# A change to a kernel

A Trainium2 kernel in raw Bass. Each change is traced through the code before it is run; then its result is given, and at the end why.

## The inputs

From the reference program:

~~~python
D_MODEL = 1024
BATCH = 1
SEQ = 256
DEPTH = 2
DEC_BATCH = 8
DEC_SEQ = 4
PAST_LEN = 1024
PAGE_SIZE = 128
HEAD_DIM = 64
ROT_DIM = HEAD_DIM // 4
ROPE_THETA = 500000.0
EPS = 1e-6
BLK = 128
NEG = -1e30
H_A = 8
Q_LORA = 384
KV_LORA = 256
NOPE_A = 64
ROPE_A = 32
V_A = 64
MLA_SCALE = (NOPE_A + ROPE_A) ** -0.5
H_B = 8
DIL_PATTERNS = ((128, 1), (512, 4), (2048, 16))
B_WINDOW = 2048
H_C = 16
KV_C = 4
C_WINDOW = 128
F_DENSE = 2816
N_EXPERTS = 8
TOP_K = 2
F_EXPERT = 3584
N_AB = (DEPTH + 1) // 2
N_C = DEPTH // 2
OFF_KV = Q_LORA
OFF_KR = Q_LORA + KV_LORA
OFF_B = Q_LORA + KV_LORA + ROPE_A
D_IN_AB = OFF_B + 3 * H_B * HEAD_DIM
D_CAT_AB = H_A * V_A + H_B * HEAD_DIM
D_QKV_C = (H_C + 2 * KV_C) * HEAD_DIM
kernel_name = 'hybrid_mla_dilated_swa_sink_moe_step'
F32 = jnp.float32
~~~

The reference program's inputs, by name, type and shape:

~~~text
x_prompt: float32 [1, 256, 1024]
x_sample: float32 [8, 4, 1024]
c_prompt: float32 [1, 1024]
c_sample: float32 [8, 1024]
cache_mla_ckv: float32 [1, 80, 128, 256]
cache_mla_krope: float32 [1, 80, 128, 32]
cache_b_k: float32 [1, 8, 1024, 8, 64]
cache_b_v: float32 [1, 8, 1024, 8, 64]
cache_c_k: float32 [1, 8, 128, 4, 64]
cache_c_v: float32 [1, 8, 128, 4, 64]
page_table: int32 [8, 8]
w_ada: float32 [2, 1024, 6144]
b_ada: float32 [2, 6144]
g_pre_mix: float32 [2, 1024]
g_post_mix: float32 [2, 1024]
g_pre_ffn: float32 [2, 1024]
g_post_ffn: float32 [2, 1024]
w_in_ab: float32 [1, 1024, 2208]
g_q_a: float32 [1, 384]
w_q_b: float32 [1, 384, 768]
g_kv_a: float32 [1, 256]
w_kv_b: float32 [1, 256, 8, 128]
w_out_ab: float32 [1, 1024, 1024]
w_ffd_in: float32 [1, 1024, 5632]
w_ffd_out: float32 [1, 2816, 1024]
w_qkv_c: float32 [1, 1024, 1536]
sinks_c: float32 [1, 16]
w_out_c: float32 [1, 1024, 1024]
w_router: float32 [1, 1024, 8]
b_router: float32 [1, 8]
w_moe_in: float32 [1, 8, 1024, 7168]
w_moe_out: float32 [1, 8, 3584, 1024]
~~~

## The kernel

This version passes the check below. Parts that the changes do not touch are left out, as marked.

~~~python
from contextlib import ExitStack
import numpy as np
import concourse.bass as bass
from concourse import mybir
F32 = mybir.dt.float32
I32 = mybir.dt.int32
U32 = mybir.dt.uint32
ALU = mybir.AluOpType
ACT = mybir.ActivationFunctionType
AX_X = mybir.AxisListType.X
D, P, KD = 1024, 128, 8
NTP, NB, TS = 256, 8, 4
NS = NB * TS
NT = NTP + NS
TILES = [(0, 128), (128, 128), (256, 32)]
# ... lines 16 to 19 left out
FD, NE, FE = 2816, 8, 3584
NFD, NFE = FD // P, FE // P
# ... lines 22 to 26 left out
MLA_SCALE = float(NOPE + RA) ** -0.5
HD_SCALE = float(HD) ** -0.5
EPS, NEG = 1e-6, -1e30
THETA = 500000.0
NARROW, EXTRA = 64, 16
# ... lines 32 to 37 stand in the diff
NMSLOT = 7
MIX = 14336
TAIL = NMSLOT * SLOT
BCOLS = 5 * 128
C_ID, C_ONE, C_UP, C_IC, C_I8 = 0, 128, 256, 384, 384 + PICK
C_RA = C_I8 + 8
C_RB = C_RA + 3 * 64
C_CM = C_RB + 3 * 32
C_EPS = C_CM + 128
NCST = C_EPS + 1
M_A, M_B, M_C, M_SB, M_NA, M_NB = 0, 384, 768, 1152, 1152 + BCOLS, 1152 + BCOLS + 256
# ... lines 49 to 90 left out
GROUPS = ("B", "A", "B", "A")
# ... lines 92 to 126 left out
    at, slot, before, arrived, total = {}, {}, {}, {}, [0] * NSLOT
    holds = [None] * NSLOT
    for n, (kind, j, dmas) in enumerate(plan):
        i = n if n < NSLOT else min(range(NSLOT), key=lambda i: done[holds[i]])
        before[n] = None if n < NSLOT else at[holds[i]]
# ... lines 132 to 145 left out
def build(nc, t_in, t_out):
    plan, at, slot, before, arrived = ring_plan()
# ... lines 148 to 155 left out
    with ctx:
        def sb(name, shape, dt=F32):
            return ctx.enter_context(nc.sbuf_tensor(name, shape, dt))
        def sem(name):
            return ctx.enter_context(nc.semaphore(name))
# ... lines 161 to 163 left out
        xT = sb("xT", [P, KD, NT])
        work = sb("work", [P, 3 * KD * NT])
        z = sb("z", [P, 6624])
        o_or_q = sb("o_or_q", [P, KD * NT])
# ... lines 168 to 170 left out
        coef = sb("coef", [P, 4, KD, 9])
        cst = sb("cst", [P, NCST])
# ... lines 173 to 185 left out
        ss = sb("ss", [P, 3, 6])
        hT = work[:, 0:2304].rearrange("p (k n) -> p k n", k=KD)
        fT = work[:, 2304:4608].rearrange("p (k n) -> p k n", k=KD)
        sq = work[:, 4608:6912].rearrange("p (k n) -> p k n", k=KD)
# ... lines 190 to 240 left out
        def wslot(c):
            n = slots[c % NMSLOT]
            return big[:, n * SLOT:n * SLOT + SLOT]
        act_a = z[:, 0:FCH * 256].rearrange("p (j n) -> p j n", j=FCH)
# ... lines 245 to 259 stand in the diff
        E_BANK = ((0, 1, 2, 1), (3, 1, 2, 1))
        G_BANK = (0, 1, 2)
# ... lines 262 to 265 left out
        gate = rt[:, 84:96].rearrange("p (t n) -> p t n", t=3)
        oh = rt[:, 96:144].rearrange("p (w t n) -> p w t n", w=2, t=3)
        mask = rt[:, 144:168].rearrange("p (t n) -> p t n", t=3)
        gates = rt[:, 168:195].rearrange("p (n t) -> p n t", t=3)
        posm = rt[:, 195:222].rearrange("p (n t) -> p n t", t=3)
        cur = rt[:, 222:228].rearrange("p (w t) -> p w t", w=2)
# ... lines 272 to 274 left out
        passes_i = rt[:, 267:268].bitcast(I32)
        silu_d = z[:, 22 * NT:23 * NT]
        ps = ctx.enter_context(nc.psum_tensor("ps", [P, 8 * 512], F32))
        def bank(i, n=512, at_=0, rows=P):
            return ps[0:rows, 512 * i + at_:512 * i + at_ + n]
        ident = cst[:, C_ID:C_ID + 128]
# ... lines 281 to 288 left out
        sq_done, sq_added, stat_done, std_done = sem("squares_done"), sem("squares_added"), sem("sums_done"), sem("std_done")
        h_part, h_done, x_upd = sem("h_before_shift"), sem("h_done"), sem("x_updated")
# ... lines 291 to 308 left out
        y_tp, y_cp, s_out = sem("y_transposed"), sem("y_copied"), sem("stored")
        s_out0 = sem("stored_layer0")
        s_out1 = sem("stored_layer1")
        chain_v = sem("vector_chain")
        htok_tp, htok_cp, lg_done, lg_cp = sem("htok_transposed"), sem("htok_copied"), sem("logits_done"), sem("logits_copied")
        ge_done, msk_done, pos_done, pass_rdy = sem("gate_exp_done"), sem("route_masks_done"), sem("positions_done"), sem("passes_ready")
        e_gu, e_si, e_act = sem("e_gate_up_done"), sem("e_silu_done"), sem("e_act_done")
# ... lines 316 to 328 stand in the diff
        s_tp, s_pcA, s_pcV = sem("group_probs_transposed"), sem("group_probsT_copied_act"), sem("group_probsT_copied_vec")
        s_pv, s_o, s_oc = sem("group_values_used"), sem("group_rows_done"), sem("group_rows_copied")
# ... lines 331 to 376 left out
            return copy(kcT_c[:, i, :, :], bank(b, 256).rearrange("p (j n) -> p j n", j=2))
        def copy_fill(copy, s, i, f, n):
# ... lines 379 to 384 stand in the diff
        for kind, j, _n in plan:
            g = j // 3
            used.append({
# ... lines 388 to 397 left out
        def _(sp):
# ... lines 399 to 415 left out
            def put(kind, j):
# ... lines 417 to 421 left out
                if kind == "in_ab":
                    c0, w = ((0, 384), (384, 288), (672, 512), (1184, 512), (1696, 512))[j]
# ... lines 424 to 478 left out
            def expert_loads(it, e):
# ... lines 480 to 495 left out
                for q in range(FCH):
# ... lines 497 to 499 left out
                    else:
                        sp.wait_ge(e_g, FCH * it + (j + 1))
                    put_out(q)
            def pass_body(it0):
                with sp.Fori(0, NE) as e:
                    expert_loads(it0 + e, e)
# ... lines 506 to 509 left out
            sp.wait_ge(pass_rdy, 1)
            npass = sp.value_load(passes_i[0:1, :], min_val=1, max_val=MAXPASS)
# ... lines 512 to 517 stand in the diff
            gp.dma_start(ptab[:, :], t_in["page_table"].rearrange("b g -> (b g)").rearrange("(a n) -> a n", a=1)).then_inc(s_pt, 16)
            gp.dma_start(gqkv[:, 0:QL], t_in["g_q_a"].broadcast_to([P, QL])).then_inc(s_ld, 16)
            gp.dma_start(gqkv[:, QL:QL + KV], t_in["g_kv_a"].broadcast_to([P, KV])).then_inc(s_ld, 16)
            gp.dma_start(sinks[:, :], t_in["sinks_c"].broadcast_to([P, HC])).then_inc(s_ld, 16)
            gp.dma_start(brout[:, :], t_in["b_router"].broadcast_to([P, NE])).then_inc(s_ld, 16)
            with nc.allow_non_contiguous_dma(reason="64 single values"):
                gp.dma_start(sinkr[:, :], t_in["sinks_c"].rearrange("a (h o) -> h a o", o=1).broadcast_to([HC, TS, 1])).then_inc(s_ld, 16)
            gp.dma_start(wrout[:, :, :], t_in["w_router"][0].rearrange("(k p) e -> p k e", p=P)).then_inc(s_ld, 16)
            gp.dma_start(kvb[:, :, :], t_in["w_kv_b"][0].rearrange("(c p) h n -> p c (h n)", p=P)).then_inc(s_ld, 16)
            gp.dma_start(msk, t_in["msk"][:, :]).then_inc(s_ld, 16)
            def store(dst, src, s):
                gp.dma_start(dst, src).then_inc(s, 16)
# ... lines 530 to 543 left out
            for g in range(2):
                if g:
                    gp.wait_ge(k_used, KT_AT[2])
                with gp.Fori(0, 4) as b:
                    for i in range(NPG):
                        page = gp.value_load(ptab[0:1, bass.ds(NPG * b + (4 * NPG * g + i), 1)], min_val=0, max_val=kr.shape[0] - 1)
                        gp.dma_start(krb[:, bass.ds(32 * b + 128 * i, 32)],
                                     kr[bass.ds(page, 1), :, :].rearrange("a s c -> (a s) c")).then_inc(s_kr, 16)
            gp.wait_ge(z_rdy, 11)
            gp.wait_ge(z_cp, 24)
            store(t_out["p_ck"][:, :], z_c[:, 1, 1024:1280], s_out1)
# ... lines 555 to 573 stand in the diff
            def landed(kind, j):
                pe.wait_ge(s_in[slot_of(kind, j)], arrived[at[(kind, j)]])
            def sums(n):
                if n % 2 or n == 0:
                    pe.wait_ge(sq_added, (n + 1) // 2 + 1)
                    mm(bank(7, NT), ones, sq[:, 0, :], start=True, stop=True).then_inc(stat_done, 1)
                    return
                for k in range(KD):
                    pe.wait_ge(sq_done, 8 * n + k + 1)
                    last = mm(bank(7, NT), ones, sq[:, k, :], start=(k == 0), stop=(k == KD - 1))
                last.then_inc(stat_done, 1)
# ... lines 585 to 1038 left out
            for t, (t0, n) in enumerate(TILES):
                for kk in range(2):
                    i = 2 * t + kk
                    if i >= 2:
                        pe.wait_ge(htok_cp, i - 1)
                    for k in range(4):
                        last = tp(bank(4 + i % 2, 128, 128 * k, n), hT[:, 4 * kk + k, t0:t0 + n], ident)
                    last.then_inc(htok_tp, 1)
            pe.wait_ge(msk_done, 1)
            for t in range(3):
                for tt in range(t + 1):
                    last = mm(bank(1, 8, 8 * t), cst[:, C_UP:C_UP + 128] if tt == t else ones, mask[:, tt, :],
                              start=(tt == 0), stop=(tt == t))
# ... lines 1052 to 1074 stand in the diff
                pe.wait_ge(e_act, NFE * it + (4 * j + 5))
                if j:
                    pe.wait_ge(e_tc, FCH * it + j)
# ... lines 1078 to 1080 left out
            def narrow_in(it, j, g, w):
                b = E_BANK[j % 2][0]
                if j >= 2 and g == 0:
                    pe.wait_ge(e_act, NFE * it + (4 * j - 3))
# ... lines 1085 to 1110 left out
            def ffn_in(it, cols):
                for j in range(FCH):
                    w = [wslot(2 * j + g).rearrange("p (k m) -> p k m", k=KD) for g in range(2)]
                    if cols:
                        weights_in(it, 2 * j)
                        weights_in(it, 2 * j + 1)
                        for i in range(4):
                            wide_in(it, j, i, w, cols)
                    else:
# ... lines 1120 to 1128 stand in the diff
                    w = wslot(q).rearrange("p (f m) -> p f m", f=4)
                    for i in range(4):
                        half, m = i // 2, i % 2
                        for d in range(2):
                            last = mm(ps[64 * d:64 * d + 64, 512 * 5:512 * 6], actT[:, q, 128 * m + 64 * half:128 * m + 64 * half + 64],
                                      w[:, i, 512 * d:512 * d + 512], start=(q == 0 and i == 0), stop=(q == FCH - 1 and i == 3))
# ... lines 1135 to 1215 stand in the diff
                        pe.br("first_done")
            def first_pass():
                pe.br_cond(**to_over(tokens_of(0), 0))
                for e in range(NE):
                    with nc.body(f"small{e}", valid_engines=[pe.engine]):
                        if e + 1 < NE:
                            tokens = tokens_of(e + 1)
                            ahead = pe.mark_branch_hint_location()
# ... lines 1224 to 1230 stand in the diff
                            pe.br("first_done").branch_hint(ahead)
                for e in range(NE):
                    with nc.body(f"over{e}", valid_engines=[pe.engine]):
# ... lines 1234 to 1236 left out
                for e in range(NE):
                    large(e, CAP, f"most{e}", f"past{e}")
                    if e + 1 < NE:
                        with nc.body(f"past{e}", valid_engines=[pe.engine]):
# ... lines 1241 to 1264 stand in the diff
                return nc.scalar.activation(out, in_, f, **kw)
            def fn_copy(out, in_):
                return fn(out, in_, ACT.Copy)
            def std(n):
                act.wait_ge(stat_done, n + 1)
                fn(rstd[:, :], bank(7, NT), ACT.Sqrt, scale=1.0 / D, bias=cst[:, C_EPS:C_EPS + 1]).then_inc(std_done, 1)
            def add_shift(n, l, w):
                for k in range(KD):
                    act.wait_ge(h_part, 9 * n + k + 2)
                    fn(hT[:, k, 0:NTP], hT[:, k, 0:NTP], ACT.Identity, bias=mod[:, l, 24 * w + k, 0:1]).then_inc(h_done, 1)
# ... lines 1275 to 1300 left out
            for j, w in enumerate((384, 288, 512, 512, 512)):
# ... lines 1302 to 1334 left out
                if j < 2:
                    act.wait_ge(z_cp, nz)
                    for t, (t0, n) in enumerate(TILES):
                        last = fn(ss[0:n, t, 2 + j:3 + j], ss[0:n, t, j:j + 1], ACT.Sqrt, scale=1.0 / (QL, KV)[j],
                                  bias=cst[0:n, C_EPS:C_EPS + 1])
# ... lines 1340 to 1417 left out
            def unit_out(u):
# ... lines 1419 to 1430 left out
                else:
                    for r in range(2):
                        for j in range(2):
                            c0 = 512 * out_bank(u) + 64 * j + 16 * (2 * j + r)
# ... lines 1435 to 1501 left out
            for j in range(3):
                for t, (t0, n) in enumerate(TILES):
# ... lines 1504 to 1520 left out
                    nz += 1
                    if nz - 15 <= NLATE:
# ... lines 1523 to 1528 stand in the diff
            act.wait_ge(s_out1, 4 * 16)
            for t, (t0, n) in enumerate(TILES):
                for kk in range(2):
                    i = 2 * t + kk
                    act.wait_ge(htok_tp, i + 1)
                    fn(htok[t][0:n, 512 * kk:512 * kk + 512], bank(4 + i % 2, 512, 0, n), ACT.Copy).then_inc(htok_cp, 1)
            act.wait_ge(lg_cp, 1)
            fn(gate[:, :, 1:2], gate[:, :, 0:1], ACT.Exp).then_inc(ge_done, 1)
            def gather_copy(idx):
# ... lines 1538 to 1587 stand in the diff
            nv = [0]
            def link(ins):
                nv[0] += 1
                ins.then_inc(chain_v, 1)
                dve.wait_ge(chain_v, nv[0])
            def sample(t, k0=0, k1=KD):
                return t[:, k0:k1, NTP:NT].rearrange("p k (b t) -> p k b t", t=TS)
            def per_batch(t):
                return t[:, :, 1:9].unsqueeze(3).broadcast_to([P, KD, NB, TS])
# ... lines 1597 to 1612 left out
            def add_square(n, k):
# ... lines 1614 to 1616 left out
                ins = V.tensor_tensor(sq[:, 0, :], sq[:, 0, :], sq[:, k, :], ALU.add)
# ... lines 1618 to 1621 left out
            def post_norm(n, m, w):
                g = coef[:, 2 * w + 1, :, :]
                for k in range(KD):
                    if m == 3:
                        dve.wait_ge(sq_done, 8 * n + k + 1)
                    else:
                        dve.wait_ge(f_cp, 8 * m + k + 1)
                    add_square(n, k)
                    V.tensor_scalar(fT[:, k, 0:NTP], fT[:, k, 0:NTP], g[:, k, 0:1], None, ALU.mult)
                    last = V.tensor_tensor(fT[:, k, NTP:NT].rearrange("p (b t) -> p b t", t=TS),
                                           fT[:, k, NTP:NT].rearrange("p (b t) -> p b t", t=TS),
                                           g[:, k, 1:9].unsqueeze(2).broadcast_to([P, NB, TS]), ALU.mult)
                link(last)
                dve.wait_ge(std_done, n + 1)
                link(V.reciprocal(rinv[:, :], rstd[:, :]))
                base = nv[0]
                def scaled(k):
                    nv[0] += 1
                    V.tensor_tensor(fT[:, k, :], fT[:, k, :], rinv[:, :], ALU.mult).then_inc(chain_v, 1)
                scaled(0)
                for k in range(KD):
                    if k + 1 < KD:
                        scaled(k + 1)
                    dve.wait_ge(chain_v, base + k + 1)
                    V.tensor_tensor(xT[:, k, :], xT[:, k, :], fT[:, k, :], ALU.add).then_inc(x_upd, 1)
# ... lines 1647 to 1782 left out
            def unit_max(u):
# ... lines 1784 to 1791 left out
                scale = MLA_SCALE if kind[0] == "A" else HD_SCALE
# ... lines 1793 to 1918 left out
            for p0, p1 in ((NS, 64), (64, P)):
                V.memset(o_or_q[p0:p1, 0:D], 0.0)
            V.memset(oh, 0.0)
# ... lines 1922 to 1930 stand in the diff
            link(last)
            for t, (t0, n) in enumerate(TILES):
# ... lines 1933 to 1945 left out
            link(last)
            V.tensor_tensor(mask, oh[:, 0, :, :], oh[:, 1, :, :], ALU.add).then_inc(msk_done, 1)
            dve.wait_ge(ge_done, 1)
# ... lines 1949 to 1958 stand in the diff
                                        op0=ALU.add, op1=ALU.mult))
            link(V.tensor_scalar(posm[:, 0:NE, :].rearrange("p n t -> p t n"), pm_t, -1.0, None, ALU.add))
            link(V.tensor_reduce(passes, bank(1, 8, 24), AX_X, ALU.max))
            for q in range(1, MAXPASS):
                V.tensor_scalar(cnt[:, q:q + 1], passes, float(CAP * q), None, ALU.is_gt)
            V.memset(cnt[:, MAXPASS:MAXPASS + 1], 1.0)
            link(V.memset(cnt[:, 0:1], 0.0))
# ... lines 1966 to 2039 stand in the diff
        "w_in_ab", "g_q_a", "w_q_b", "g_kv_a", "w_kv_b", "w_out_ab", "w_ffd_in", "w_ffd_out", "w_qkv_c", "sinks_c",
        "w_out_c", "w_router", "b_router", "w_moe_in", "w_moe_out"]
_OUTS = [("y_prompt", (NTP, D), (1, NTP, D)), ("y_sample", (NS, D), (NB, TS, D)),
# ... lines 2043 to 2048 left out
def kernel(**inputs):
# ... lines 2050 to 2052 left out
    arrays, t_in, t_out = {}, {}, {}
    cst, msk = shape_constants()
    for name, a in [(n, inputs[n]) for n in _INS] + [("cst", cst), ("msk", msk)]:
        a = np.ascontiguousarray(a)
        arrays[f"in_{name}"] = a
        t_in[name] = nc.dram_tensor(f"in_{name}", a.shape, mybir.dt.from_np(a.dtype), kind="ExternalInput").ap()
    for name, shape, _ in _OUTS:
        t_out[name] = nc.dram_tensor(f"out_{name}", shape, F32, kind="ExternalOutput").ap()
# ... lines 2061 to 2063 left out
~~~

## The check

Each version is built for the chip and then run in the instruction-level simulator with its race detector on. The run must end, and the outputs must be finite and agree with the reference within bounds. A version can fail by a data race, a semaphore race, a deadlock, NaN or inf, wrong values, a read of memory that it has not written, or a refusal by the build. The simulator fills memory that was never written with NaN and refuses most reads of bytes that still belong to an earlier tile.

## Change 1, to the kernel above

~~~diff
--- before.py
+++ after.py
@@ -32,6 +32,8 @@
 CAP = P + EXTRA
 MAXPASS = -(-NT // CAP)
 PICK = CAP + P
+ROWS = CAP * MAXPASS
+STORES = 7
 FCH = FE // 512
 SLOT = 4096
 NSLOT = 4
@@ -245,15 +247,26 @@
         act_b = z[:, FCH * 256:FCH * (256 + 3 * CAP)].rearrange("p (j i n) -> p j i n", j=FCH, i=3)
         a_at = FCH * (256 + 3 * CAP)
         actT = z[:, a_at:a_at + FCH * 256].rearrange("p (j n) -> p j n", j=FCH)
-        oeT = z[:, a_at:a_at + KD * CAP].rearrange("p (k n) -> p k n", k=KD)
         tail = big[:, TAIL:NSLOT * SLOT + MIX]
         hsel = tail[:, 0:KD * CAP].rearrange("p (k n) -> p k n", k=KD)
-        putT = [tail[:, KD * CAP:KD * CAP + NT], tail[0:EXTRA, KD * CAP + NT:KD * CAP + 2 * NT]]
+        place_at = KD * CAP
+        dprod = tail[:, place_at:place_at + 48].rearrange("p (w t n) -> p w t n", w=2, t=3)
+        dpos = tail[:, place_at + 48:place_at + 72].rearrange("p (t n) -> p t n", t=3)
+        destf = tail[:, place_at + 72:place_at + 78].rearrange("p (w t) -> p w t", w=2)
+        dest = tail[:, place_at + 80:place_at + 86].bitcast(I32)
+        offf = tail[0:1, place_at + 96:place_at + 136].rearrange("p (w n) -> p w n", w=5)
+        offs = tail[0:1, place_at + 144:place_at + 168].bitcast(I32)
         rt = tail[:, KD * CAP + 2 * NT:2048]
         sil = [gqkv[:, 0:256], gqkv[:, 256:512]]
-        otok = [work[:, 0:512], work[:, 512:1024], work[0:EXTRA, 1024:2048]]
-        rest_rows, rest_put = work[:, 1024:2048], tail[:, KD * CAP + NT:KD * CAP + 2 * NT]
-        gpl = work[:, 2 * D:2 * D + 2]
+        o_half = [work[:, 0:512], work[:, 512:1024]]
+        o_rest = work[:, 1024:1280]
+        zeros = work[:, 2304:3328]
+        xtk = work[:, 2304:3328]
+        post_last = o_or_q[:, D + 3 * PICK:D + 3 * PICK + KD * NS].rearrange("p (k n) -> p k n", k=KD)
+        xtk_rest = work[0:EXTRA, 3328:4352]
+        r_at = [[wslot(0)[:, 2048 * t + 1024 * w:2048 * t + 1024 * w + D] for w in range(2)] for t in range(2)]
+        r_at.append([wslot(1)[:, 1024 * w:1024 * w + D] for w in range(2)])
+        x_last, squares = wslot(1)[0:NS, 2048:3072], wslot(1)[:, 3072:4096]
         cnt_i = work[0:1, 2 * D + 8:2 * D + 16].bitcast(I32)
         htok = [work[:, 4608:4608 + D], work[:, 4608 + D:4608 + 2 * D], o_or_q[:, 0:D]]
         pick = o_or_q[:, D:D + 3 * PICK].rearrange("p (t n) -> p t n", t=3)
@@ -316,13 +329,14 @@
         e_in = [sem(f"expert_weights_in{i}") for i in range(NMSLOT)]
         e_g, e_o = sem("e_gate_weights_used"), sem("e_out_weights_used")
         e_t, e_tc = sem("e_act_turned"), sem("e_act_turned_copied")
-        e_oeA, e_oeV, e_tp = sem("e_outT_copied_act"), sem("e_outT_copied_vec"), sem("e_out_tokens_ready")
+        e_tok, e_st = sem("e_tokens_loaded"), sem("e_rows_stored")
+        s_zero, z_set, s_place = sem("rows_cleared"), sem("zeros_set"), sem("tokens_placed")
+        dest_rdy, off_rdy = sem("places_ready"), sem("store_offsets_ready")
+        s_back = [sem(f"rows_back{t}") for t in range(3)]
+        y_g, y_f, y_q, y_s, y_xs = (sem("y_first_scaled"), sem("y_mixed"), sem("y_squared"), sem("y_std"), sem("y_last_x_copied"))
         e_ocA, e_ocV = sem("e_out_copied_act"), sem("e_out_copied_vec")
-        e_cb, e_add = sem("combine_done"), sem("combine_added")
         e_pick, e_gat, e_gcpA, e_gcpV = sem("pick_ready"), sem("gathered"), sem("gather_copied_act"), sem("gather_copied_vec")
-        e_ptp, e_pcp = sem("put_transposed"), sem("put_copied")
         chain_e = sem("vector_chain_experts")
-        rest_zero = sem("rest_rows_cleared")
         k_used, s_kr = sem("key_tile_used"), sem("rope_keys_loaded")
         s_new, s_ncp = sem("new_token_scores_done"), sem("new_token_scores_copied")
         s_mx, s_ex, s_rl = sem("group_max_done"), sem("group_exp_done"), sem("group_sum_inverted")
@@ -379,6 +393,8 @@
             kb = kbuf[(KT_AT[s] + i) % 2]
             w = 128 if GROUPS[s] == "A" and f == 2 else 512
             return copy(kb[:, 512 * f:512 * f + w], bank(5 + n % 3, w))
+        xe = nc.dram_tensor("expert_tokens", ((NE + 1) * ROWS, D), F32, kind="Internal").ap()
+        ye = nc.dram_tensor("expert_rows", (NE * ROWS + P, D), F32, kind="Internal").ap()
         block = ctx.enter_context(nc.Block())
         unit_at = {unit: u for u, unit in enumerate(units)}
         used = []
@@ -512,6 +528,10 @@
             with sp.If(npass > 1):
                 with sp.Fori(1, npass) as p_:
                     pass_body(NE * p_)
+            for t, (t0, n) in enumerate(TILES):
+                sp.wait_ge(y_cp, t + 1)
+                out = t_out["y_prompt"][t0:t0 + n, :] if t < 2 else t_out["y_sample"][:, :]
+                sp.dma_start(out, r_at[t][1][0:n, :]).then_inc(s_out, 16)
         @block.gpsimd
         def _(gp):
             nc.gpsimd.memset(wukT[64:128, :, :], 0.0).then_inc(w_zero, 1)
@@ -555,19 +575,57 @@
             store(t_out["p_cv"][:, :], z_c[:, 1, 1280:1536], s_out1)
             store(t_out["s_ck"][:, :], z_c[0:NS, 2, 1024:1280], s_out1)
             store(t_out["s_cv"][:, :], z_c[0:NS, 2, 1280:1536], s_out1)
-            gp.wait_ge(htok_tp, 6)
-            gp.wait_ge(lg_done, 1)
-            nc.gpsimd.memset(rest_rows, 0.0)
-            nc.gpsimd.memset(rest_put, 0.0).then_inc(rest_zero, 1)
-            for kk in range(2):
-                cols = slice(512 * kk, 512 * kk + 512)
-                gp.wait_ge(y_cp, 3 * kk + 3)
-                for t in range(2):
-                    store(t_out["y_prompt"][128 * t:128 * t + 128, cols], htok[t][:, cols], s_out)
-                store(t_out["y_sample"][:, cols], htok[2][0:NS, cols], s_out)
+            nc.gpsimd.memset(zeros, 0.0).then_inc(z_set, 1)
+            gp.wait_ge(z_set, 1)
+            every = xe.rearrange("(r p) d -> p r d", p=96)
+            for i in range(0, 27, 9):
+                gp.dma_start(every[:, i:i + 9, :], zeros[0:96, :].unsqueeze(1).broadcast_to([96, 9, D])).then_inc(s_zero, 16)
+            gp.wait_ge(s_zero, 3 * 16)
+            def rows_at(i):
+                return bass.IndirectOffsetOnAxis(ap=i, axis=0)
+            gp.wait_ge(htok_cp, 6)
+            gp.wait_ge(dest_rdy, 1)
+            for t, (t0, n) in enumerate(TILES):
+                for w in range(2):
+                    gp.indirect_dma_start(xe[:, :], rows_at(dest[0:n, 3 * w + t:3 * w + t + 1]), htok[t][0:n, :], None).then_inc(s_place, 16)
+            gp.wait_ge(s_place, 6 * 16)
+            gp.wait_ge(off_rdy, 1)
+            def tokens_in(row):
+                gp.dma_start(xtk, xe[bass.ds(row, P), :]).then_inc(e_tok, 16)
+                gp.dma_start(xtk_rest, xe[bass.ds(row + P, EXTRA), :]).then_inc(e_tok, 16)
+            def rows_out(row, row1, col1, row2):
+                gp.dma_start(ye[bass.ds(row, 64), 0:512], o_half[0][0:64, :]).then_inc(e_st, 16)
+                gp.dma_start(ye[bass.ds(row1, 64), bass.ds(col1, 512)], o_half[0][64:128, :]).then_inc(e_st, 16)
+                gp.dma_start(ye[bass.ds(row2, P), 512:1024], o_half[1]).then_inc(e_st, 16)
+                for c in range(4):
+                    gp.dma_start(ye[bass.ds(row + P, EXTRA), 256 * c:256 * c + 256], o_rest[32 * c:32 * c + EXTRA, :]).then_inc(e_st, 16)
+            def offset(i, most):
+                return gp.value_load(offs[0:1, i:i + 1], min_val=0, max_val=most)
+            for e in range(NE):
+                gp.wait_ge(e_gat, e + 1)
+                tokens_in((e + 1) * ROWS)
+                row1, col1, row2 = offset(e, NE * ROWS - 64), offset(NE + e, 512), offset(2 * NE + e, NE * ROWS)
+                gp.wait_ge(e_ocA, e + 1)
+                gp.wait_ge(e_ocV, e + 1)
+                rows_out(e * ROWS, row1, col1, row2)
+            gp.wait_ge(e_st, 16 * STORES * NE)
+            npass = gp.value_load(passes_i[0:1, :], min_val=1, max_val=MAXPASS)
+            with gp.If(npass > 1):
+                gp.wait_ge(e_gat, NE + 1)
+                tokens_in(CAP)
+                with gp.Fori(0, NE) as e:
+                    gp.wait_ge(e_gat, e + (NE + 2))
+                    tokens_in((e + 1) * ROWS + CAP)
+                    gp.wait_ge(e_ocA, e + (NE + 1))
+                    gp.wait_ge(e_ocV, e + (NE + 1))
+                    rows_out(e * ROWS + CAP, e * ROWS + (CAP + 64), 0, e * ROWS + CAP)
+                gp.wait_ge(e_st, 32 * STORES * NE)
+            for t, (t0, n) in enumerate(TILES):
+                for w in range(2):
+                    gp.indirect_dma_start(r_at[t][w][0:n, :], None, ye[:, :], rows_at(dest[0:n, 3 * w + t:3 * w + t + 1])).then_inc(s_back[t], 16)
             gp.wait_ge(s_out0, 8 * 16)
             gp.wait_ge(s_out1, 4 * 16)
-            gp.wait_ge(s_out, 6 * 16)
+            gp.wait_ge(s_out, 3 * 16)
         @block.tensor
         def _(pe):
             mm, tp = nc.tensor.matmul, nc.tensor.transpose
@@ -1052,23 +1110,20 @@
             for tt in range(3):
                 last = mm(bank(1, 8, 24), ones, mask[:, tt, :], start=(tt == 0), stop=(tt == 2))
             last.then_inc(pos_done, 1)
-            def gather(idx, tokens_ready=False):
+            def gather(idx):
                 pe.wait_ge(e_pick, idx)
                 for k in range(KD):
                     for t, (t0, n) in enumerate(TILES):
                         last = mm(bank(G_BANK[k // 3], CAP, CAP * (k % 3)), htok[t][:, 128 * k:128 * k + 128],
                                   pick[:, t, 0:CAP], start=(t == 0), stop=(t == 2))
-                        if tokens_ready and k == 0 and t == 0:
-                            last.then_inc(e_tp, 1)
                 last.then_inc(e_gat, 1)
-            def turn_choice(it, cols):
-                pe.wait_ge(e_add, NE * it + 2)
-                for b, c0, c in ((5, 0, P), (6, P, EXTRA))[:-(-cols // P)] if cols else ((5, CAP, P),):
-                    for t, (t0, n) in enumerate(TILES):
-                        tp(bank(b, n, t0, c), pick[0:n, t, c0:c0 + c], ident[0:n, 0:n])
-                    for t, (t0, n) in enumerate(TILES):
-                        last = mm(bank(b, 1, 300, c), pick[:, t, c0:c0 + c], cur[:, 1, t:t + 1], start=(t == 0), stop=(t == 2))
-                last.then_inc(e_ptp, 1)
+            def turn_tokens(idx):
+                pe.wait_ge(e_tok, 32 * (idx - 1))
+                for k in range(KD):
+                    tp(bank(k // 4, P, 128 * (k % 4)), xtk[:, 128 * k:128 * k + 128], ident)
+                for k in range(KD):
+                    last = tp(bank(2, EXTRA, EXTRA * k), xtk_rest[:, 128 * k:128 * k + 128], ident[0:EXTRA, 0:EXTRA])
+                last.then_inc(e_gat, 1)
             def weights_in(it, c):
                 pe.wait_ge(e_in[c % NMSLOT], 48 * it + 16 * (c // NMSLOT + 1))
             def act_turn(it, j):
@@ -1120,9 +1175,12 @@
                         for g in range(2):
                             weights_in(it, 2 * j + g)
                             narrow_in(it, j, g, w[g])
-                    if j == 2:
-                        turn_choice(it, cols)
-            def narrow_out(it):
+            def halves_copied(it, again):
+                if again:
+                    pe.wait_ge(e_ocA, it)
+                    pe.wait_ge(e_ocV, it)
+            def narrow_out(it, idx, again):
+                halves_copied(it, again)
                 for q in range(FCH):
                     weights_in(it, 2 * FCH + q)
                     pe.wait_ge(e_tc, FCH * it + (q + 1))
@@ -1135,81 +1193,51 @@
                     last.then_inc(e_o, 1)
                     if q == 0:
                         act_turn(it, FCH - 1)
-            def wide_out(it, cols):
+                    if q == 2:
+                        pe.wait_ge(e_act, NFE * it + (NFE + 4))
+                        turn_tokens(idx)
+            def wide_out(it, idx, again, cols):
                 pe.wait_ge(e_act, NFE * it + (NFE + 4))
+                halves_copied(it, again)
                 for q in range(FCH):
                     weights_in(it, 2 * FCH + q)
                     w = wslot(q).rearrange("p (f m) -> p f m", f=4)
                     for i in range(4):
                         act = act_b[:, q, i - 1, 0:cols] if i else act_a[:, q, 0:cols]
-                        for k in range(KD):
-                            last = mm(bank(5 + k // 3, cols, CAP * (k % 3)), w[:, i, 128 * k:128 * k + 128], act,
-                                      start=(q == 0 and i == 0 and k % 3 == 0), stop=(q == FCH - 1 and i == 3),
-                                      skip_group_check=True)
-                        if q == 0 and i == 0:
+                        first, final = q == 0 and i == 0, q == FCH - 1 and i == 3
+                        for d in range(2):
+                            last = mm(bank(5 + d), act[:, 0:P], w[:, i, 512 * d:512 * d + 512], start=first, stop=final)
+                        if first:
                             last.then_inc(e_t, 1)
+                        for c in range(4 if cols > P else 0):
+                            last = mm(ps[32 * c:32 * c + EXTRA, 512 * 7:512 * 7 + 256], act[:, P:CAP], w[:, i, 256 * c:256 * c + 256],
+                                      start=first, stop=final)
                     last.then_inc(e_o, 1)
-            def out_transposes(it, cols):
-                pe.wait_ge(e_oeA, it + 1)
-                pe.wait_ge(e_oeV, it + 1)
-                for k in range(KD):
-                    last = tp(bank(5 + k // 4, 128, 128 * (k % 4)), oeT[:, k, 0:P], ident)
-                for k in range(KD if cols > P else 0):
-                    last = tp(bank(3 + k // 4, 128, 128 * (k % 4), EXTRA), oeT[:, k, P:CAP], ident)
-                last.then_inc(e_tp, 1)
-            def combine(it, cols):
-                pe.wait_ge(e_ocA, it + 1)
-                pe.wait_ge(e_ocV, it + 1)
-                for i, k in enumerate((0, 4, 1, 5, 2, 6, 3, 7)):
-                    if i >= 3:
-                        pe.wait_ge(e_add, NE * it + i)
-                    out = bank((5, 6, 7)[i % 3], NT)
-                    d = k // 4
-                    c0 = 128 * (k % 4)
-                    if cols:
-                        last = mm(out, otok[d][:, c0:c0 + 128], putT[0], start=True, stop=cols <= P)
-                        if cols > P:
-                            last = mm(out, rest_rows[:, 128 * k:128 * k + 128], rest_put, start=False, stop=True)
-                    else:
-                        last = mm(out, otok[0][64 * d:64 * d + 64, c0:c0 + 128], putT[0][64 * d:64 * d + 64, :], start=True, stop=True)
-                    last.then_inc(e_cb, 1)
-            def body(it, p_, cols):
+                    if q == 2:
+                        turn_tokens(idx)
+            def body(it, p_, cols, again=True):
                 ffn_in(it, cols)
-                pe.wait_ge(e_pcp, it + 1)
                 if cols:
-                    wide_out(it, cols)
+                    wide_out(it, it + p_ + 2, again, cols)
                 else:
-                    narrow_out(it)
-                gather(it + p_ + 2, not cols)
-                if cols:
-                    out_transposes(it, cols)
-                combine(it, cols)
+                    narrow_out(it, it + p_ + 2, again)
             def tokens_of(e):
                 return pe.value_load(cnt_i[0:1, bass.ds(e, 1)], min_val=0, max_val=NT)
             def hidden_copied(it, p_):
                 pe.wait_ge(e_gcpA, it + p_ + 1)
                 pe.wait_ge(e_gcpV, it + p_ + 1)
-            def expert(it, e, p_):
-                hidden_copied(it, p_)
-                tokens = tokens_of(e)
-                with pe.If(tokens > p_ * CAP + NARROW):
-                    with pe.If(tokens <= p_ * CAP + P):
-                        body(it, p_, P)
-                    with pe.Else():
-                        body(it, p_, CAP)
-                with pe.Else():
-                    body(it, p_, 0)
             def to_over(tokens, e):
                 return dict(cond=tokens > NARROW, on_true=f"over{e}", on_false=f"small{e}")
-            def pass_body(it0, p_):
+            def second_pass():
                 with pe.Fori(0, NE) as e:
-                    expert(it0 + e, e, p_)
+                    hidden_copied(NE + e, 1)
+                    body(NE + e, 1, CAP)
             def large(e, cols, name, next_large):
                 with nc.body(name, valid_engines=[pe.engine]):
                     if e + 1 < NE:
                         tokens = tokens_of(e + 1)
                         ahead = pe.mark_branch_hint_location()
-                    body(e, 0, cols)
+                    body(e, 0, cols, e > 0)
                     if e + 1 < NE:
                         pe.br_cond(tokens <= NARROW, on_true=f"small{e + 1}", on_false=next_large).branch_hint(ahead)
                     else:
@@ -1224,7 +1252,7 @@
                         else:
                             ahead = pe.mark_branch_hint_location()
                         hidden_copied(e, 0)
-                        body(e, 0, 0)
+                        body(e, 0, 0, e > 0)
                         if e + 1 < NE:
                             pe.br_cond(**to_over(tokens, e + 1)).branch_hint(ahead)
                         else:
@@ -1241,24 +1269,34 @@
                             pe.br(f"over{e + 1}")
                 nc.switch_bb("first_done")
             pe.wait_ge(pass_rdy, 1)
-            pe.wait_ge(rest_zero, 1)
             gather(1)
             first_pass()
             npass = pe.value_load(passes_i[0:1, :], min_val=1, max_val=MAXPASS)
             with pe.If(npass > 1):
-                with pe.Fori(1, npass) as p_:
-                    pe.wait_ge(e_gcpA, 9 * p_)
-                    pe.wait_ge(e_gcpV, 9 * p_)
-                    gather(9 * p_ + 1)
-                    pass_body(NE * p_, p_)
-            pe.wait_ge(e_add, 64 * npass + 2)
-            sums(7)
-            for kk in range(2):
-                pe.wait_ge(x_upd, 24 + 4 * kk + 4)
-                for t, (t0, n) in enumerate(TILES):
-                    for k in range(4):
-                        last = tp(bank(3 * kk + t, 128, 128 * k, n), xT[:, 4 * kk + k, t0:t0 + n], ident)
-                    last.then_inc(y_tp, 1)
+                pe.wait_ge(e_gcpA, NE + 1)
+                pe.wait_ge(e_gcpV, NE + 1)
+                turn_tokens(NE + 2)
+                second_pass()
+            pe.wait_ge(e_gcpA, (NE + 1) * npass)
+            pe.wait_ge(e_gcpV, (NE + 1) * npass)
+            pe.wait_ge(e_tc, FCH * NE * npass)
+            for t in range(2):
+                for k in range(KD):
+                    last = tp(bank(2 * t + k // 4, 128, 128 * (k % 4)), xT[:, k, 128 * t:128 * t + 128], ident)
+                last.then_inc(y_tp, 1)
+            pe.wait_ge(e_ocA, NE * npass)
+            pe.wait_ge(e_ocV, NE * npass)
+            for k in range(KD):
+                last = tp(bank(4 + k // 4, 128, 128 * (k % 4), NS), xT[:, k, NTP:NT], ident)
+            last.then_inc(y_tp, 1)
+            for k in range(KD):
+                last = mm(bank(6 + k // 4, 128, 128 * (k % 4)), coef[:, 3, k, 0:1].broadcast_to([P, P]), ident, start=True, stop=True)
+            last.then_inc(y_tp, 1)
+            pe.wait_ge(y_xs, 1)
+            pe.wait_ge(off_rdy, 2)
+            for k in range(KD):
+                last = mm(bank(4 + k // 4, 128, 128 * (k % 4), NS), post_last[:, k, :], ident, start=True, stop=True)
+            last.then_inc(y_tp, 1)
         @block.scalar
         def _(act):
             def fn(out, in_, f, **kw):
@@ -1523,6 +1561,7 @@
                         late_copy(20 + nz - 16)
             t_copies(act, fn_copy, True, T_1, len(t_dst))
             attention1()
+            act.wait_ge(s_zero, 3 * 16)
             f_out(2, 5)
             x_squares(2)
             add_shift(3, 1, 1)
@@ -1538,50 +1577,53 @@
                 act.wait_ge(e_gat, idx)
                 fn(hsel[:, 0:3, :], bank(G_BANK[0], 3 * CAP).rearrange("p (k n) -> p k n", k=3), ACT.Copy)
                 fn(hsel[:, 6:8, :], bank(G_BANK[2], 2 * CAP).rearrange("p (k n) -> p k n", k=2), ACT.Copy).then_inc(e_gcpA, 1)
-            def expert(it, p_):
+            def tokens_copy(idx):
+                act.wait_ge(e_gat, idx)
+                fn(hsel[:, 0:4, 0:P], bank(0).rearrange("p (k n) -> p k n", k=4), ACT.Copy).then_inc(e_gcpA, 1)
+            def expert(it, p_, again=True):
                 for j in range(FCH):
-                    if j == 3:
-                        act.wait_ge(e_ptp, it + 1)
-                        for w, c in enumerate((P, EXTRA)):
-                            fn(putT[w], bank(5 + w, NT, 0, c), ACT.Copy)
-                            last = fn(gpl[0:c, w:w + 1], bank(5 + w, 1, 300, c), ACT.Copy)
-                        last.then_inc(e_pcp, 1)
                     for i, b in enumerate(E_BANK[j % 2]):
                         w = CAP if i else 256
                         act.wait_ge(e_gu, NFE * it + (4 * j + i + 1))
                         act.wait_ge(e_act, NFE * it + (4 * j + i + 3))
                         fn(sil[i % 2][:, 0:w], bank(b, w), ACT.Silu).then_inc(e_si, 1)
+                tokens_copy(it + p_ + 2)
                 act.wait_ge(e_o, FCH * it + (FCH + NMSLOT))
-                fn(oeT[:, 0:3, :], bank(5, 3 * CAP).rearrange("p (k n) -> p k n", k=3), ACT.Copy)
-                fn(oeT[:, 6:8, :], bank(7, 2 * CAP).rearrange("p (k n) -> p k n", k=2), ACT.Copy).then_inc(e_oeA, 1)
-                act.wait_ge(e_pcp, it + 1)
-                act.wait_ge(e_tp, it + 1)
-                fn(otok[0], bank(5), ACT.Copy, scale=gpl[:, 0:1])
-                fn(otok[2][:, 0:512], bank(3, 512, 0, EXTRA), ACT.Copy, scale=gpl[0:EXTRA, 1:2]).then_inc(e_ocA, 1)
-                gather_copy(it + p_ + 2)
-            def pass_body(it0, p_):
+                if again:
+                    act.wait_ge(e_st, 16 * STORES * it)
+                fn(o_half[0], bank(5), ACT.Copy)
+                fn(o_rest, bank(7, 256), ACT.Copy).then_inc(e_ocA, 1)
+            def second_pass():
                 with act.Fori(0, NE) as e:
-                    expert(it0 + e, p_)
+                    expert(NE + e, 1)
             def first_pass():
                 for e in range(NE):
-                    expert(e, 0)
+                    expert(e, 0, e > 0)
             gather_copy(1)
             first_pass()
             act.wait_ge(pass_rdy, 1)
             npass = act.value_load(passes_i[0:1, :], min_val=1, max_val=MAXPASS)
             with act.If(npass > 1):
-                with act.Fori(1, npass) as p_:
-                    gather_copy(9 * p_ + 1)
-                    pass_body(NE * p_, p_)
-            act.wait_ge(e_add, 64 * npass + 2)
-            for k in range(KD):
-                fn(sq[:, k, :], fT[:, k, :], ACT.Square).then_inc(sq_done, 1)
-            std(7)
-            for i in range(6):
-                kk, t = i // 3, i % 3
+                tokens_copy(NE + 2)
+                second_pass()
+            act.wait_ge(y_tp, 3)
+            fn(x_last, ps[0:NS, 512 * 4:512 * 6], ACT.Copy).then_inc(y_xs, 1)
+            def first_scaled(t):
                 n = TILES[t][1]
-                act.wait_ge(y_tp, i + 1)
-                fn(htok[t][0:n, 512 * kk:512 * kk + 512], bank(i, 512, 0, n), ACT.Copy).then_inc(y_cp, 1)
+                act.wait_ge(s_back[t], 32)
+                fn(r_at[t][0][0:n, :], r_at[t][0][0:n, :], ACT.Copy, scale=gate[0:n, t, 2:3]).then_inc(y_g, 1)
+            def root(t):
+                n = TILES[t][1]
+                act.wait_ge(y_f, t + 1)
+                fn(squares[0:n, :], r_at[t][0][0:n, :], ACT.Square, accum_out=ss[0:n, t, 0:1]).then_inc(y_q, 1)
+                act.wait_ge(y_q, t + 1)
+                fn(ss[0:n, t, 1:2], ss[0:n, t, 0:1], ACT.Sqrt, scale=1.0 / D, bias=cst[0:n, C_EPS:C_EPS + 1]).then_inc(y_s, 1)
+            first_scaled(0)
+            first_scaled(1)
+            root(0)
+            first_scaled(2)
+            root(1)
+            root(2)
         @block.vector
         def _(dve):
             V = nc.vector
@@ -1922,9 +1964,7 @@
             V.memset(gate, 0.0)
             V.memset(posm, -1.0)
             V.memset(topf, 0.0)
-            V.memset(gates, 0.0).then_inc(e_add, 2)
             V.memset(cnt, 0.0).then_inc(e_act, 4)
-            link(V.memset(fT, 0.0))
             dve.wait_ge(lg_done, 1)
             for t, (t0, n) in enumerate(TILES):
                 last = V.tensor_tensor(logit[0:n, t, :], bank(0, 8, 8 * t, n), brout[0:n, :], ALU.add)
@@ -1949,10 +1989,6 @@
             link(V.tensor_scalar(gate[:, :, 2:3], gate[:, :, 1:2], 1.0, None, ALU.add))
             link(V.reciprocal(gate[:, :, 2:3], gate[:, :, 2:3]))
             link(V.tensor_tensor(gate[:, :, 3:4], gate[:, :, 2:3], gate[:, :, 1:2], ALU.mult))
-            for w in range(2):
-                last = V.tensor_tensor(oh[:, w, :, :], oh[:, w, :, :], gate[:, :, 2 + w:3 + w].broadcast_to([P, 3, NE]), ALU.mult)
-            link(last)
-            link(V.tensor_tensor(gates[:, 0:NE, :].rearrange("p n t -> p t n"), oh[:, 0, :, :], oh[:, 1, :, :], ALU.add))
             dve.wait_ge(msk_done, 1)
             dve.wait_ge(pos_done, 1)
             link(V.scalar_tensor_tensor(out=pm_t, in0=bank(1, 24).rearrange("p (t n) -> p t n", t=3), scalar=1.0, in1=mask,
@@ -1966,74 +2002,91 @@
             link(V.tensor_reduce(passes, cnt[:, 1:MAXPASS + 1], AX_X, ALU.add))
             V.tensor_copy(cnt_i, bank(1, 8, 24, 1))
             V.tensor_copy(passes_i, passes).then_inc(pass_rdy, 1)
-            ne = [0]
-            def elink(ins, base):
-                ne[0] += 1
-                ins.then_inc(chain_e, 1)
-                dve.wait_ge(chain_e, base + ne[0])
-            def choose(e, gathered, turned, base):
-                if gathered is not None:
-                    dve.wait_ge(e_gat, gathered)
-                    dve.wait_ge(e_ptp, turned)
-                V.tensor_copy(cur[:, 0:1, :], posm[:, bass.ds(e, 1), :])
-                elink(V.tensor_copy(cur[:, 1:2, :], gates[:, bass.ds(e, 1), :]), base)
+            def choose_first():
+                link(V.tensor_copy(cur[:, 0:1, :], posm[:, 0:1, :]))
                 for t in range(3):
                     last = V.tensor_scalar(pick[:, t, :], iota_c, cur[:, 0, t:t + 1], None, ALU.is_equal)
                 last.then_inc(e_pick, 1)
+            def places():
+                each = cst[:, C_I8:C_I8 + 8].unsqueeze(1).broadcast_to([P, 3, NE])
+                link(V.scalar_tensor_tensor(out=dpos, in0=each, scalar=float(ROWS), in1=bank(1, 24).rearrange("p (t n) -> p t n", t=3),
+                                            op0=ALU.mult, op1=ALU.add))
+                for w in range(2):
+                    last = V.tensor_tensor(dprod[:, w, :, :], oh[:, w, :, :], dpos, ALU.mult)
+                link(last)
+                link(V.tensor_reduce(destf, dprod, AX_X, ALU.add))
+                V.tensor_copy(dest, destf.rearrange("p w t -> p (w t)")).then_inc(dest_rdy, 1)
+                over, base, row1, col1, row2 = (offf[:, i, :] for i in range(5))
+                V.tensor_scalar(over, bank(1, 8, 24, 1), float(NARROW), None, ALU.is_gt)
+                link(V.tensor_scalar(base, cst[0:1, C_I8:C_I8 + 8], float(ROWS), None, ALU.mult))
+                V.scalar_tensor_tensor(out=row1, in0=over, scalar=64.0, in1=base, op0=ALU.mult, op1=ALU.add)
+                V.tensor_scalar(col1, over, -512.0, 512.0, ALU.mult, ALU.add)
+                link(V.scalar_tensor_tensor(out=row2, in0=base, scalar=float(-NE * ROWS), in1=over, op0=ALU.add, op1=ALU.mult))
+                link(V.tensor_scalar(row2, row2, float(NE * ROWS), None, ALU.add))
+                V.tensor_copy(offs, offf[:, 2:5, :].rearrange("p w n -> p (w n)")).then_inc(off_rdy, 1)
+                V.tensor_copy(post_last.rearrange("p k (b t) -> p k b t", t=TS), per_batch(coef[:, 3, :, :])).then_inc(off_rdy, 1)
             def gather_copy(idx):
                 dve.wait_ge(e_gat, idx)
                 V.tensor_copy(hsel[:, 3:6, :], bank(G_BANK[1], 3 * CAP).rearrange("p (k n) -> p k n", k=3)).then_inc(e_gcpV, 1)
-            def expert(it, e, p_, base):
+            def tokens_copy(idx):
+                dve.wait_ge(e_gat, idx)
+                V.tensor_copy(hsel[:, 4:8, 0:P], bank(1).rearrange("p (k n) -> p k n", k=4))
+                V.tensor_copy(hsel[:, :, P:CAP], bank(2, KD * EXTRA).rearrange("p (k n) -> p k n", k=KD)).then_inc(e_gcpV, 1)
+            def expert(it, p_, again=True):
                 def turned_copy(j):
                     dve.wait_ge(e_t, FCH * it + (j + 1))
                     V.tensor_copy(actT[:, j, :], bank(4, 256)).then_inc(e_tc, 1)
                 for j in range(FCH):
                     if j:
                         turned_copy(j - 1)
-                    if j == 4:
-                        choose(e + 1, it + p_ + 1, it + 1, base)
                     for i, b in enumerate(E_BANK[j % 2]):
                         w = CAP if i else 256
                         dve.wait_ge(e_si, NFE * it + (4 * j + i + 1))
                         out = act_b[:, j, i - 1, :] if i else act_a[:, j, :]
                         V.tensor_tensor(out, bank(b, w, 256), sil[i % 2][:, 0:w], ALU.mult).then_inc(e_act, 1)
                 turned_copy(FCH - 1)
+                tokens_copy(it + p_ + 2)
                 dve.wait_ge(e_o, FCH * it + (FCH + NMSLOT))
-                V.tensor_copy(oeT[:, 3:6, :], bank(6, 3 * CAP).rearrange("p (k n) -> p k n", k=3)).then_inc(e_oeV, 1)
-                dve.wait_ge(e_pcp, it + 1)
-                dve.wait_ge(e_tp, it + 1)
-                V.tensor_scalar(otok[1], bank(6), gpl[:, 0:1], None, ALU.mult)
-                V.tensor_scalar(otok[2][:, 512:1024], bank(4, 512, 0, EXTRA), gpl[0:EXTRA, 1:2], None, ALU.mult).then_inc(e_ocV, 1)
-                gather_copy(it + p_ + 2)
-                for i, k in enumerate((0, 4, 1, 5, 2, 6, 3, 7)):
-                    dve.wait_ge(e_cb, NE * it + (i + 1))
-                    V.tensor_tensor(fT[:, k, :], bank((5, 6, 7)[i % 3], NT), fT[:, k, :], ALU.add).then_inc(e_add, 1)
-            def pass_body(it0, p_, base):
+                if again:
+                    dve.wait_ge(e_st, 16 * STORES * it)
+                V.tensor_copy(o_half[1], bank(6)).then_inc(e_ocV, 1)
+            def second_pass():
                 with dve.Fori(0, NE) as e:
-                    ne[0] = 0
-                    expert(it0 + e, e, p_, base + e)
-                assert ne[0] == 1
+                    expert(NE + e, 1)
             def first_pass():
                 for e in range(NE):
-                    expert(e, e, 0, 1)
-            ne[0] = 0
-            choose(0, None, None, 0)
+                    expert(e, 0, e > 0)
+            choose_first()
+            places()
             gather_copy(1)
-            ne[0] = 0
             first_pass()
             dve.wait_ge(pass_rdy, 1)
             npass = dve.value_load(passes_i[0:1, :], min_val=1, max_val=MAXPASS)
             with dve.If(npass > 1):
-                with dve.Fori(1, npass) as p_:
-                    dve.wait_ge(e_pick, 9 * p_)
-                    ne[0] = 0
-                    base = 10 * p_ - 1
-                    elink(V.tensor_scalar(posm[:, :, :], posm[:, :, :], float(-CAP), None, ALU.add), base)
-                    choose(0, 9 * p_, 8 * p_, base)
-                    gather_copy(9 * p_ + 1)
-                    pass_body(NE * p_, p_, 10 * p_ + 1)
-            dve.wait_ge(e_add, 64 * npass + 2)
-            post_norm(7, 3, 1)
+                tokens_copy(NE + 2)
+                second_pass()
+            def mixed(t):
+                n = TILES[t][1]
+                dve.wait_ge(s_back[t], 32)
+                dve.wait_ge(y_g, t + 1)
+                V.scalar_tensor_tensor(out=r_at[t][0][0:n, :], in0=r_at[t][1][0:n, :], scalar=gate[0:n, t, 3:4], in1=r_at[t][0][0:n, :],
+                                       op0=ALU.mult, op1=ALU.add).then_inc(y_f, 1)
+            def normed(t):
+                n = TILES[t][1]
+                f, y = r_at[t][0][0:n, :], r_at[t][1][0:n, :]
+                dve.wait_ge(y_s, t + 1)
+                link(V.reciprocal(ss[0:n, t, 2:3], ss[0:n, t, 1:2]))
+                dve.wait_ge(y_tp, 5 if t == 2 else 4)
+                c = ps[0:n, 512 * 4:512 * 6] if t == 2 else ps[0:n, 512 * 6:512 * 8]
+                link(V.scalar_tensor_tensor(out=f, in0=f, scalar=ss[0:n, t, 2:3], in1=c, op0=ALU.mult, op1=ALU.mult))
+                x = x_last if t == 2 else ps[0:n, 1024 * t:1024 * t + 1024]
+                V.tensor_tensor(y, f, x, ALU.add).then_inc(y_cp, 1)
+            mixed(0)
+            mixed(1)
+            normed(0)
+            mixed(2)
+            normed(1)
+            normed(2)
     return nc
 _INS = ["x_prompt", "x_sample", "c_prompt", "c_sample", "cache_mla_ckv", "cache_mla_krope", "cache_b_k", "cache_b_v",
         "cache_c_k", "cache_c_v", "page_table", "w_ada", "b_ada", "g_pre_mix", "g_post_mix", "g_pre_ffn", "g_post_ffn",
~~~

### Trace

1. The diff, in order.
   - Constants: `ROWS` = 288 (CAP = 144, MAXPASS = 2), `STORES` = 7.
   - Views: `oeT`, `putT`, `otok` and `gpl` go. `dprod`, `dpos`, `destf`, `dest`, `offf`, `offs` come in `tail`; `zeros`/`xtk`, `xtk_rest`, `o_half`, `o_rest` in `work`; `post_last` in `o_or_q`; `r_at`, `x_last`, `squares` in wslots 0 and 1.
   - Semaphores: combine and put ones go; `e_tok`, `e_st`, `s_zero`, `s_place`, `dest_rdy`, `off_rdy`, `s_back`, `y_*` come.
   - DRAM: `xe` (2592 rows), `ye` (2432 rows).
   - sync: final stores. gpsimd: clear, scatter, token loads, row stores, gather back.
   - tensor: `turn_tokens`, new `wide_out`, no combine, new tail transposes.
   - scalar and vector: `tokens_copy`, `places`, `choose_first`, row-wise final norm.

2. Views in `tail`. It has 30720 - 28672 = 2048 columns, `place_at` = 1152, and `rt` starts at 1728. `offs` ends at 1152+168 = 1320. `dest` takes 1232 to 1238 and `offf` 1248 to 1288. Nothing overlaps. `post_last` takes 1840 to 2096 of 2304 columns. `xtk_rest` ends at 4352, below `htok` at 4608.

3. Clearing `xe`. `every` gives 96 × 27 = 2592 rows, and three DMAs of 9 cover 0 to 26. Could the `zeros` memset hit live `fT`? ACT has `act.wait_ge(s_zero, 3 * 16)` before `f_out(2, 5)`, so later `fT` writes follow both the memset and the DMA reads. Whether attention of layer 1 uses those columns is in left-out lines.

4. Scatter and token loads. `dest` is expert × 288 plus position; a token's two experts differ, so rows are unique. For idx 2, `turn_tokens` waits `e_tok` ≥ 32; gpsimd issues that load after `e_gat` ≥ 1. For idx 9 the wait is 256 and eight calls have given 256. In pass two, idx 10 needs 288, met by `tokens_in(CAP)`, and idx 18 needs 544, met by the last trip (288 + 8 × 32). The last load ends at row 8·288+144+144 = 2592, in bounds.

5. Row stores. For at most 64 tokens `over` = 0: row1 = base, col1 = 512, row2 = 2304, the spare 128 rows. For more: row1 = base+64, col1 = 0, row2 = base. These match the narrow layout (columns split over partition halves of bank 5) and the wide layout (banks 5 and 6). Do two experts write the spare rows at once? ACT and Vector wait `e_st` ≥ 112·it before refilling `o_half`, so the earlier stores have landed.

6. Expert banks. In `narrow_out` at q = 2 PE waits `e_act` ≥ NFE·it+NFE+4 before `turn_tokens` writes banks 0 to 2, so the SiLU and multiply readers are finished. The next expert's `hidden_copied` orders its writes behind the token copies. Banks 5 to 7 are held by `halves_copied`. The bank 7 remainders lie at partitions 32c, one quadrant each; the Trainium skill's PSUM page clears accumulation bits per bank and quadrant, so four open groups there do not disturb each other.

7. Final part. `e_gcpA` totals 1+8 = 9, or 18 after two passes, matching `(NE + 1) * npass`. Banks 4 and 5 are rewritten only after `y_xs`; `normed` waits `y_tp` 4 or 5. `x_last` and `r_at` are written after every expert's output is done, so weight slots 0 and 1 are idle. This order closes.

8. The start of the experts: who reads bank 1, and when? On Vector, `choose_first()` ends with `last.then_inc(e_pick, 1)`. `places()` comes after it and reads `in1=bank(1, 24)...` in its first instruction, then `bank(1, 8, 24, 1)` for `over`. Before the change the last Vector reads of the position bank were the count copies ahead of `pass_rdy`.

   On PE, after `pe.wait_ge(pass_rdy, 1)`, comes `gather(1)`. It waits only `e_pick` ≥ 1 and writes `bank(G_BANK[k // 3], CAP, CAP * (k % 3))` with `G_BANK = (0, 1, 2)`. For k = 0 to 2 (nine matmuls) it writes bank 0; for k = 3 it writes bank 1, columns 0 to 143. Those columns contain 0 to 23 (positions) and 24 to 31 (counts), exactly what `places` reads.

9. Does anything order the two? Candidates in turn.
   - `pass_rdy` fires before `choose_first`, so it comes too early.
   - `e_pick` is attached to the third `pick` instruction, before any instruction of `places`.
   - `dest_rdy` and the first `off_rdy` increment are awaited by gpsimd; PE awaits `off_rdy` ≥ 2 only in its tail, after all experts.
   - `chain_v`, used by `link`, is awaited by Vector itself.
   - The pacing of nine matmuls is time, not a semaphore.
   
   Both `gather` and `places` are printed whole, so no left-out wait can lie inside them. The `over` read comes five linked instructions after `dpos`, so it is likely to overlap the write in time too. By the Trainium skill, a TensorE write and a Vector read of one bank and quadrant at once raise a collision and can return wrong data; a semaphore guard by bank is required, and it is missing.

10. Other spots. `off_rdy` gets two increments from one in-order engine, and the wait for 1 needs only the first. The broadcast stationary operand `coef[:, 3, k, 0:1].broadcast_to([P, P])` has step 0, within the weight-load step range the skill gives. `r_at[t][1]` is read by `mixed` and rewritten by `normed`, ordered through `y_f`, `y_q` and `y_s`. No cyclic wait appears: `tokens_in` for the next expert precedes the row stores of this one.

11. Weighing. Space, indices, counts and values agree. The one fault is the unordered pair on PSUM bank 1: `places` reading positions and counts while `gather(1)` writes k = 3. It exists on every run and every route through the experts, before any output; if timing lost, offsets would also be corrupted, but the race detector should see the missing order first. The forecast is a data race.

Verdict before the run: it fails with a data race (chance of passing: 5 in 100).

### Result

The version failed with a data race.

~~~text
PsumBankConflict: PSUM bank conflict (core 0): PE WRITE(ps) and the earlier DVE READ(ps) both use PSUM bank 1, partitions 0-31, and nothing orders them: the earlier instruction is DVE instruction #795 and engine PE is only synchronized with DVE instructions through #794.
Prior Instruction I-24295 : DVE TensorScalarPtr out=[dt.float32@big_set+29872:[[30720, 128], [1, 24]]] in=[dt.float32@cst_set+656:[[1081, 128], [0, 3], [1, 8]], 288, dt.float32@ps_set+512:[[4096, 128], [1, 24]]] op0=AluOpType.mult reverse0=False op1=AluOpType.add reverse1=False apply_transpose=False is_tensor_scalar_addr=False is_scalar_tensor_tensor=True is_tensor_tensor_scan=False negate_second_output=False  update:S[vector_chain]++1
Current Instruction I-6785 :  PE Matmult out=[dt.float32@ps_set+512:[[4096, 128], [1, 144]]] in=[dt.float32@o_or_q_set+1024:[[2304, 128], [1, 144]], dt.float32@work_set+4992:[[6912, 128], [1, 128]]] start_tensor_calc=True stop_tensor_calc=False tile_size=(128, 128) tile_position=(0, 0) 
~~~

## Trying a fix

Steps 8 and 9 found this fault. DVE #795, I-24295, is the `dpos` read of `bank(1, 24)` in `places`; PE I-6785 is the k = 3 matmul of `gather(1)`, 144 columns from 512. PE holds only DVE #794, the third `pick` with `e_pick`.

~~~diff
--- before.py
+++ after.py
@@ -2057,6 +2057,6 @@
                 for e in range(NE):
                     expert(e, 0, e > 0)
+            places()
             choose_first()
-            places()
             gather_copy(1)
             first_pass()
~~~

With `places()` first, `e_pick` follows both bank 1 reads, the positions and the counts, in Vector order, so `gather(1)` cannot write before them. No count changes: `link` numbers itself in code order, and `places` waits for nothing that needs `e_pick`, so no cycle arises. The views stay disjoint. What remains is a fault hidden behind this one, in the DRAM row traffic, the first writes over old `work` columns or the final row-wise norm. Chance of passing: 70 in 100.

The patched version passed the check.

The passing run confirms that `places()` before `choose_first()` closes the reported pair, and shows no second fault; the patched version was not run on a chip. The patch cures the fault with real order. It gives up the chance for `gather(1)` to run beside the rest of `places()`, such as the offsets and the `post_last` copy, which read no PSUM.

## Why change 1 failed

An increment on a compute instruction covers that instruction and the compute ahead of it on that engine, not what stands behind it, so reads placed behind `e_pick` have no cover. The check demands that order for each bank; the Trainium skill's PSUM page asks for the same guard. Before the change, the Vector reads of positions and counts all stood ahead of `e_pick`.

A chip would be exposed too (not run): an overlap raises a collision and can spoil the read, and a late `over` read would find gathered values, which could misplace the stores.

The trace in hindsight. The forecast was right, and steps 8 and 9 decided it. The pass of the patched version bears out step 11, that this was the one fault the check would find.

Step 9 has one false count: "comes five linked instructions after `dpos`". `over` is the fifth instruction after `dpos`, and only two of the four between them are linked: the second `dprod` product and the `tensor_reduce`. The finding does not rest on it.

The failing run settles that neither `pass_rdy` nor `chain_v` orders the pair; it reports the `dpos` read and says nothing of `over`. That `over` overlaps in time stays a guess. Step 6's claim about `hidden_copied` is printed for the small bodies and the second pass, but rests on left-out lines for the large ones. Step 3 said itself that attention of layer 1 is not shown; the patched version passed the check over those lines.

Step 10 leans on a rule that does not apply: the step range is given for the fast weight load, which the TensorE page limits to non-fp32 weights, and `coef` is fp32. Step 11's "before any output" holds for the `y` rows only: `act.wait_ge(s_out1, 4 * 16)` puts the four layer 1 cache stores ahead of the pair.

To carry over. When a change adds reads of a PSUM bank after the instruction whose semaphore lets TensorE refill that bank, check that every such read carries or precedes the increment on the same engine, or is covered by another semaphore that TensorE awaits before the refill.
